# A change to a kernel

A Trainium2 kernel in raw Bass. Each change is traced through the code before it is run; then its result is given, and at the end why.

## The inputs

From the reference program:

~~~python
D_MODEL = 1024
BATCH = 1
SEQ = 512
DEPTH = 1
BRANCH_WIDTH = D_MODEL
N_BRANCH = 3
EPS = 1e-6
NEG_INF = -1e30
FORCED = 1e4
LRU_WIDTH = BRANCH_WIDTH
LRU_BLOCKS = 8
LRU_BLOCK = LRU_WIDTH // LRU_BLOCKS
CONV_WIDTH = 4
LRU_C = 8.0
NSA_HEADS = 16
NSA_KV_HEADS = 4
NSA_GROUP = NSA_HEADS // NSA_KV_HEADS
NSA_HEAD_DIM = BRANCH_WIDTH // NSA_HEADS
NSA_WIDTH = NSA_HEADS * NSA_HEAD_DIM
CMP_BLOCK = 32
CMP_STRIDE = 16
CMP_HIDDEN = 256
SLC_BLOCK = 64
SLC_TOP_N = 8
SLC_Q_BLOCK = 64
WINDOW = 256
Q_BLOCK = 128
GLA_HEADS = 4
GLA_KEY_WIDTH = D_MODEL // 2
GLA_VALUE_WIDTH = BRANCH_WIDTH
GLA_DK = GLA_KEY_WIDTH // GLA_HEADS
GLA_DV = GLA_VALUE_WIDTH // GLA_HEADS
GLA_GATE_RANK = 16
GLA_TAU = 16.0
GLA_CHUNK = 32
REL_BUCKETS = 32
REL_MAX_EXACT = 16
REL_MAX_DIST = 128
D_FF = -(-8 * D_MODEL // (3 * 256)) * 256
IN_WIDTH = sum(IN_SIZES)
DEPTH_2 = 2
N_MIXERS = 2
SSD_D_INNER = 2 * D_MODEL
SSD_HEAD_DIM = 64
SSD_N_HEADS = SSD_D_INNER // SSD_HEAD_DIM
SSD_N_GROUPS = 4
def setup_inputs(seed=0):
    out = dict(first_inputs(seed))
    for name, value in second_inputs(seed + 1).items():
        if name != "x":
            out[name + "_2"] = value
    return out
def setup_inputs(seed=0):
    import zlib
    import numpy as np
    out = dict(_drawn_inputs(seed))
    spreads = {}
    factors = {'lru_b_gates': 8.0,
     'ssd_conv_b_2': 8.0,
     'ssd_d_2': 8.0,
     'ssd_norm_w_2': 8.0,
     'moe_b_router_group_2': 8.0,
     'moe_b_router_expert_2': 7.078}
    for name, (base, spread) in spreads.items():
        noise = np.random.default_rng([zlib.crc32(name.encode()), seed]).standard_normal(out[name].shape)
        drawn = base * np.exp(spread * noise) if base else spread * noise
        out[name] = jnp.asarray(drawn.astype(out[name].dtype))
    for name, factor in factors.items():
        out[name] = (out[name] * factor).astype(out[name].dtype)
    return out
~~~

## The kernel

This version passes the check below. Parts that the changes do not touch are left out, as marked.

~~~python
from contextlib import ExitStack, contextmanager
import numpy as np
import concourse.bass as bass
from concourse import mybir
from concourse.bass import ds
F32 = mybir.dt.float32
F32R = mybir.dt.float32r
I32 = mybir.dt.int32
U32 = mybir.dt.uint32
ALU = mybir.AluOpType
ACT = mybir.ActivationFunctionType
AX = mybir.AxisListType.X
P = 128
S = 512
TT = S // P
D = 1024
KD = D // P
EPS = 1e-6
NEG = -1e30
C_LRU_X, C_LRU_G, C_Q, C_KV = 0, 1024, 2048, 3072
# ... lines 21 to 29 left out
CW = 256
class Settle:
    def __init__(self, eng, sem, base=0):
        self.eng, self.sem, self.base, self.n = eng, sem, base, 0
# ... lines 34 to 39 left out
def stage(nc, *names, also=()):
    sems = [nc.alloc_semaphore(f"{n}_{nc.next_id()}") for n in names]
    with nc.Block() as block:
        yield block, sems
    for sem in RESTING:
        nc.release_semaphore(sem)
    sems = [*sems, *also]
    for sem in sems:
        nc.gpsimd.sem_clear(sem)
    RESTING[:] = sems
class Opening:
    def __init__(self, nc, K, loads, words=2 * KD * P, units=1, ahead=True):
        self.loads, self.loaded = loads, [nc.alloc_semaphore(f"opening_{nc.next_id()}") for _ in loads]
        self.nc, self.K, self.words, self.landed, self.ahead = nc, K, words, 16 * units, ahead
    def begin(self, sp, slots=slice(None)):
        for load, loaded in zip(self.loads[slots], self.loaded[slots]):
# ... lines 56 to 68 left out
    K.opening = loads and Opening(nc, K, **loads)
# ... lines 70 to 76 left out
def opening_gated(K, load, units=2):
# ... lines 78 to 93 left out
    yield dict(opening_rows(K, A.ssd_w_out_2[0]), ahead=False)
    yield opening_columns(K, A.attn_w_qkv_2[0].rearrange("(k p) m -> p k m", p=P), 0, CW)
    yield dict(opening_rows(K, A.attn_w_o_2[0]), ahead=False)
def constants(nc, K):
    K.ident = nc.alloc_sbuf_tensor("ident", [P, P], F32)
    K.vec = nc.alloc_sbuf_tensor("vec", [P, 2, P], F32)
    K.vec_rows = nc.alloc_sbuf_tensor("vec_rows", [P, 2, P], F32)
def vcol(K, name, i=0, n=1):
    half, at = K.col[name]
    return K.vec[:, half, at + i:at + i + n]
def to_channels(nc, K, src, dst, n, scale=None, residues=False, sort=False):
# ... lines 105 to 152 left out
def product(nc, out, a, b, kt, first=0, total=None):
# ... lines 154 to 171 left out
        sb = lambda part, dims: aligned(mem, nc, f"cut_{nc.next_id()}_{part}", dims, F32R)
# ... lines 173 to 188 left out
        self.tiles, self.load, self.multiply, self.evacuate, self.loads, self.bank = tiles, load, multiply, evacuate, loads, bank
# ... lines 190 to 195 left out
def tokens_jobs(nc, w, x, kt, at, evacuate, bank=None):
    half = kt // 2
    wide = lambda slot: slot.rearrange("p (k b) c -> p k (b c)", b=2)
    def multiply(second):
        first = half if second else 0
# ... lines 201 to 208 left out
def tokens_job(nc, x, kt, load, evacuate, rows=lambda t: slice(t * P, (t + 1) * P), bank=None):
# ... lines 210 to 228 left out
def project(nc, K, kt, jobs, passes=1, lead=(), beside=Beside(), begin=True, round_next=True):
# ... lines 230 to 236 left out
    first = 1 if lead else 0
# ... lines 238 to 265 left out
        cut = Cut(mem, K, nc, [P, 2, kt, CW])
# ... lines 267 to 336 left out
        self.nc, self.K, self.o = nc, K, o
# ... lines 338 to 348 left out
def project_model(nc, K, w, kt, x, tail, fresh=None, begin=True, row_scale=None, cut_at=None, slots=None):
# ... lines 350 to 452 left out
        last = nc.tensor.transpose(K.banks[:, (8 * t + k) * P:(8 * t + k + 1) * P], src[:, k * P:(k + 1) * P], K.ident[:, :])
# ... lines 454 to 461 left out
class ResidualTail:
    names = ("g_loaded", "squared", "meaned", "rooted", "inverted", "scaled", "added", "squared2", "meaned2", "rooted2", "inverted2", "normed",
             "turned", "rounded", "split")
    def __init__(self, mem, nc, K, g_row, g_next=None, term=None, junk=None):
        sb = lambda n, s: mem.enter_context(nc.sbuf_tensor(f"rn_{n}_{nc.next_id()}", s, F32))
        self.nc, self.K, self.g_row, self.g_next = nc, K, g_row, g_next
# ... lines 468 to 479 left out
    def scalar(self, act, done):
        g_loaded, squared, meaned, rooted, inverted, scaled, added, squared2, meaned2, rooted2, inverted2, normed, turned, rounded, split = self.sems
        nc, K, stat = self.nc, self.K, self.stat
        for step in range(TT + 3):
# ... lines 484 to 502 left out
            if 2 <= step < TT + 2:
                t = step - 2
                act.wait_ge(turned, t + 1)
                nc.scalar.activation(tile_columns(K.hT.hi, t), turned_tile(K, t), ACT.Copy).then_inc(rounded, 1)
    def vector(self, dve, done):
        g_loaded, squared, meaned, rooted, inverted, scaled, added, squared2, meaned2, rooted2, inverted2, normed, turned, rounded, split = self.sems
        nc, K, stat = self.nc, self.K, self.stat
        for step in range(TT + 3):
            if step < TT:
                t = step
                dve.wait_ge(squared, t + 1)
                nc.vector.tensor_scalar(stat[:, 0, 1, t:t + 1], stat[:, 0, 0, t:t + 1], 1.0 / D, EPS, ALU.mult, ALU.add).then_inc(meaned, 1)
# ... lines 515 to 526 left out
            if self.g_next is not None and 1 <= step <= TT:
                t = step - 1
                dve.wait_ge(squared2, t + 1)
                nc.vector.tensor_scalar(stat[:, 1, 1, t:t + 1], stat[:, 1, 0, t:t + 1], 1.0 / D, EPS, ALU.mult, ALU.add).then_inc(meaned2, 1)
# ... lines 531 to 535 left out
            if step >= 3:
                t = step - 3
                dve.wait_ge(rounded, t + 1)
                nc.vector.tensor_tensor(tile_columns(K.hT.lo, t), turned_tile(K, t), tile_columns(K.hT.hi, t).bitcast(F32), ALU.subtract).then_inc(split, 1)
    on_pool = None
    def tensor(self, pe):
        g_loaded, squared, meaned, rooted, inverted, scaled, added, squared2, meaned2, rooted2, inverted2, normed, turned, rounded, split = self.sems
        for t in range(TT):
# ... lines 544 to 546 left out
            if self.g_next is None:
                pe.wait_ge(added, t + 1)
                turn_tile(self.nc, self.K, self.K.x[:, t, :], t).then_inc(turned, 1)
            else:
                pe.wait_ge(normed, t + 1)
# ... lines 552 to 557 stand in the diff
        words = KD * (EG + NE)
        first = K.ahead_at - 3 * 4 * words
        at = lambda n, part, dtype: nc.alloc_sbuf_tensor_at(f"router{layer}_{part}", [P, KD, EG + NE], dtype, offset=first + 4 * n * words)
# ... lines 561 to 571 stand in the diff
        nc.gpsimd.tensor_copy(cut.hi[:, :, :], self.whole[:, :, :]).then_inc(self.rounded, 1)
        pool.wait_ge(self.rounded, 1)
        nc.gpsimd.tensor_tensor(cut.lo[:, :, :], self.whole[:, :, :], cut.hi[:, :, :].bitcast(F32), ALU.subtract).then_inc(self.is_split, 1)
    def logits(self, x, u):
# ... lines 576 to 580 left out
class LayerNormTail:
    names = ("g_loaded", "mixed", "centred", "squared", "varied", "rooted", "inverted", "shifted", "normed", "turned", "rounded", "split")
    def __init__(self, mem, nc, K, g_row, b_row, dst, sort=False, router=None):
        self.router, self.on_pool = router, router and router.split
        sb = lambda n, s: mem.enter_context(nc.sbuf_tensor(f"ln_{n}_{nc.next_id()}", s, F32))
        self.nc, self.K, self.g_row, self.b_row, self.dst, self.sort = nc, K, g_row, b_row, dst, sort
# ... lines 587 to 596 left out
        K = self.K
# ... lines 598 to 600 left out
    def vector(self, dve, done):
        g_loaded, mixed, centred, squared, varied, rooted, inverted, shifted, normed, turned, rounded, split = self.sems
        nc, K = self.nc, self.K
        for step in range(TT + 3):
            if step < TT:
# ... lines 606 to 608 left out
                nc.vector.tensor_scalar(self.mean[:, t:t + 1], self.total[:, t:t + 1], -1.0 / D, None, ALU.mult).then_inc(centred, 1)
            if 1 <= step <= TT:
                t = step - 1
                dve.wait_ge(squared, t + 1)
                nc.vector.tensor_scalar(self.var[:, t:t + 1], self.square[:, t:t + 1], 1.0 / D, LN_EPS, ALU.mult, ALU.add).then_inc(varied, 1)
# ... lines 614 to 623 left out
            if step >= 3 and isinstance(self.dst, Pair):
                t = step - 3
                dve.wait_ge(rounded, t + 1)
# ... lines 627 to 634 left out
    def scalar(self, act, done):
        g_loaded, mixed, centred, squared, varied, rooted, inverted, shifted, normed, turned, rounded, split = self.sems
        nc, K = self.nc, self.K
        for step in range(TT + 2):
# ... lines 639 to 642 left out
            if step < TT:
# ... lines 644 to 647 left out
                nc.scalar.activation(self.junk[:, :], K.x[:, t, :], ACT.Square, bias=self.mean[:, t:t + 1], accum_out=self.square[:, t:t + 1]).then_inc(squared, 1)
            if 2 <= step < TT + 2 and self.dst is not None:
# ... lines 650 to 655 left out
                last.then_inc(rounded, 1)
    def tensor(self, pe):
# ... lines 658 to 664 left out
        if self.router:
            pe.wait_ge(self.router.is_split, 1)
# ... lines 667 to 678 left out
class RecurrentUnit(Beside):
# ... lines 680 to 684 left out
        sb = lambda n, shape: mem.enter_context(nc.sbuf_tensor(f"lru_{n}", shape, F32))
        self.nc, self.K, self.A, self.xa, self.wg, self.gi, self.y = nc, K, A, xa, wg, gi, y
# ... lines 687 to 706 left out
    def scalar_before(self, act, c):
        nc, K, sp8, u = self.nc, self.K, self.sp8, self.u
        if c == 0:
            act.wait_ge(self.on("zeroed"), 1)
            for n in range(KD):
                nc.scalar.activation(self.xc[:, n, :], self.xa[:, n, 0:S], ACT.Identity, scale=vcol(K, "conv_w", n),
                                     bias=vcol(K, "conv_b", n)).then_inc(self.on("opened"), 1)
# ... lines 714 to 722 left out
    def scalar_after(self, act, c):
        nc, K, sp8, r = self.nc, self.K, self.sp8, self.r
        if c in (1, 2):
            for j in range((c - 1) * KD, c * KD):
                act.wait_ge(self.on("gate_products"), j + 1)
                nc.scalar.activation((r if c == 1 else self.gi)[:, j % KD, :], K.bank[self.BANKS[j % 4]], ACT.Sigmoid,
                                     bias=vcol(K, "lru_b", j)).then_inc(self.on("gated"), 1)
# ... lines 730 to 751 left out
        nc, K, xa, xc = self.nc, self.K, self.xa, self.xc
# ... lines 753 to 801 left out
GW = 640
N_CMP = 31
HD = 64
def entry(nc, K, A):
    rows = K.vec_rows
# ... lines 807 to 811 left out
    K.col = {}
    for half, group in enumerate(parts):
# ... lines 814 to 817 left out
    K.bias_rows = nc.dram_tensor("bias_rows", (16, GW), F32, kind="Internal").ap()
    oh_dram = nc.inline_tensor(rel_bias_constants(), name="bucket_onehot").ap()
    cuts = ((0, S), (S, GW))
    with ExitStack() as mem:
        sb = lambda n, s: mem.enter_context(nc.sbuf_tensor(f"in_{n}", s, F32))
        oh, table, bias = sb("bucket_oh", [33, GW]), sb("rel_table33", [33, 16]), sb("bias_sb", [16, GW])
        h, junk, stat = sb("h", [P, TT, D]), sb("sq", [P, 2, D]), sb("stat", [P, 3, TT])
        with stage(nc, "loaded", "table_loaded", "zeroed", "table_set", "ident_set", "vec_turned", "biased", "copied", "bias_stored",
# ... lines 826 to 844 left out
            def _(pool):
# ... lines 846 to 848 left out
                nc.gpsimd.affine_select(out=K.ident[:, :], in_=K.ident[:, :], compare_op=ALU.not_equal, fill=1.0,
                                        base=0, pattern=[[-1, P]], channel_multiplier=1).then_inc(ident_set, 1)
# ... lines 851 to 916 left out
class CompressionTables(Beside):
    J = 16
    HJ = J // 2
    def __init__(self, nc, K, A, w, spare, offset):
        self.nc, self.K, self.A, self.w = nc, K, A, w
        J, HJ, NC16 = self.J, self.HJ, S // 16
        def at(name, shape, dtype=F32):
# ... lines 924 to 928 left out
        last = at("w1", [P, HJ, 256])
        first = by_unit(K.x[:, :, :].rearrange("p t d -> p (t d)"))
# ... lines 931 to 935 left out
        self.cut = Names()
        self.cut.hi, self.cut.lo = at("cut_hi", [P, KD, LR.stop], F32R), at("cut_lo", [P, KD, LR.stop], F32R)
# ... lines 938 to 943 left out
        A, w = self.A, self.w
# ... lines 945 to 947 left out
        for kind in range(2):
# ... lines 949 to 952 left out
def compressed_and_gates(nc, K, A, src, kcT, vc, gate, bias, T):
    J, HJ, NC16 = T.J, T.HJ, S // 16
    w1, w2, pos, offsets, withpos, hid, cut = T.w1, T.w2, T.pos, T.offsets, T.withpos, T.hid, T.cut
    with stage(nc, "turned", "vec_step", "moved", "added", "products", "acted", "outputs", "stored", "bias_loaded",
# ... lines 957 to 965 left out
        def _(pool):
# ... lines 967 to 969 left out
            nc.gpsimd.affine_select(out=T.far[:, :], in_=T.far[:, :], compare_op=ALU.is_gt, fill=NEG, base=1 - P,
                                    pattern=[[1, P]], channel_multiplier=1).then_inc(far_set, 1)
# ... lines 972 to 1056 left out
        sb = lambda n, s: mem.enter_context(nc.sbuf_tensor(n, s, F32))
# ... lines 1058 to 1081 left out
        bias = sb("nsa_bias", [P, 2, 8, S + P])
# ... lines 1083 to 1111 left out
        sb = lambda n, s: mem.enter_context(nc.sbuf_tensor(f"at_{n}", s, F32))
# ... lines 1113 to 1305 left out
        before, after, whole = self.factors[:, 0], self.factors[:, 1], self.factors[:, 2, :, :, 0]
# ... lines 1307 to 1335 left out
        sb = lambda n, s: mem.enter_context(nc.sbuf_tensor(f"gla_{n}", s, F32))
# ... lines 1337 to 1349 left out
        project(nc, K, KD, jobs, beside=AcrossChunks(nc, qt, ke, decay, factors, q_from_start, k_to_end, q_last, k_first), round_next=False)
# ... lines 1351 to 1512 left out
        sb = lambda n, shape: mem.enter_context(nc.sbuf_tensor(f"glak_{n}", shape, F32))
        self.nc, self.K, self.A, self.qt, self.kt, self.ke, self.decay = nc, K, A, qt, kt, ke, decay
# ... lines 1515 to 1530 left out
        nc, K, b, e, la = self.nc, self.K, self.b, self.e, self.la
# ... lines 1532 to 1554 left out
        nc, K, b, e, la = self.nc, self.K, self.b, self.e, self.la
# ... lines 1556 to 1584 left out
def gated(nc, K, tiles, load, n_loads, x_gate, x_value, func, combine, n_combine, fresh=None):
# ... lines 1586 to 1588 left out
        cut = Cut(mem, K, nc, [P, 2, 2, KD, P])
# ... lines 1590 to 1714 left out
SG, SE, SP, SN = 4, 8, 64, 128
# ... lines 1716 to 1720 left out
        sb = lambda n, s: mem.enter_context(nc.sbuf_tensor(f"dt_{n}", s, F32))
        vec = sb("vec", [SH, 4])
        cut = Pair(mem, nc, "dt_cut", [P, KD, SH])
        e, dt, ecs, keep = (K.raw[0:SH, i * S:(i + 1) * S] for i in range(4))
        wdt = K.raw[:, 4 * S:4 * S + KD * SH].rearrange("p (k h) -> p k h", h=SH)
        bank = lambda k: K.bank[2 + k % RING]
# ... lines 1727 to 1800 left out
class Convolution(Beside):
# ... lines 1802 to 1804 left out
        self.nc, self.K, self.xbc, self.acc = nc, K, xbc, acc
        self.n_tiles = xbc.shape[1]
    def scalar_before(self, act, c):
# ... lines 1808 to 1812 left out
        for q in range(self.GROUP):
            n = c * self.GROUP + q
            self.nc.scalar.activation(self.acc[:, q, :], self.xbc[:, n, 0:S], ACT.Identity, scale=vcol(self.K, "ssd_conv_w", n),
                                      bias=vcol(self.K, "ssd_conv_b", n)).then_inc(opened, 1)
# ... lines 1817 to 1840 left out
        sb = lambda n, s: mem.enter_context(nc.sbuf_tensor(f"ssd_{n}", s, F32))
# ... lines 1842 to 1868 left out
def ssd_scan(nc, K, A, xbc, xtok, z, rows, yT):
    UNITS = [(t, g) for t in range(TT) for g in range(SG)]
    N = len(UNITS)
    GWID = SE * SP
    LAST = TT - 1
    with ExitStack() as mem:
        sb = lambda n, s: mem.enter_context(nc.sbuf_tensor(f"scan_{n}", s, F32))
# ... lines 1876 to 1887 left out
        with stage(nc, "loaded", "masked", "eps_set", "walled", "spread", "exped", "mixed", "scaled", "skipped", "produced", "decayed", "offset", "inner_added",
# ... lines 1889 to 1897 left out
            def _(pool):
# ... lines 1899 to 1901 left out
                nc.gpsimd.affine_select(out=far[:, :], in_=far[:, :], compare_op=ALU.is_ge, fill=-NEG, base=0,
                                        pattern=[[1, P]], channel_multiplier=-1).then_inc(masked, 1)
# ... lines 1904 to 1978 left out
            def channel_tiles(part, u):
                t, g = UNITS[u]
                first = g * (GWID // P)
                return part.homes[first // KD][:, first % KD:first % KD + GWID // P, t * P:(t + 1) * P]
            @block.scalar
            def _(act):
                def exponentials(u):
# ... lines 1986 to 1992 left out
                    for e in range(SE):
                        last = nc.scalar.activation(dec[:, u % 2, e, :], spread_bank[:, e * P:(e + 1) * P], ACT.Exp, scale=-1.0,
                                                    bias=rows[:, 0, t, g * SE + e:g * SE + e + 1])
                    last.then_inc(exped, 1)
                def normalize(u):
# ... lines 1998 to 2003 left out
                    nc.scalar.activation(ss[:, 1, u:u + 1], ss[:, 0, u:u + 1], ACT.Ln, scale=1.0 / GWID, bias=eps[:, :]).then_inc(logged, 1)
# ... lines 2005 to 2008 left out
                def round_high(u):
                    act.wait_ge(turned, u + 1)
                    nc.scalar.activation(channel_tiles(yT.hi, u), turn_banks[u % 2].rearrange("p (k j) -> p k j", j=P), ACT.Copy).then_inc(rounded, 1)
# ... lines 2012 to 2020 left out
            def _(dve):
# ... lines 2022 to 2024 left out
                def gather(u):
# ... lines 2026 to 2035 left out
                    nc.vector.tensor_tensor(heads(y), heads(off_bank[:, :]), per_head(rows[:, 3, t, heads_of(g)]), ALU.mult).then_inc(offset, 1)
# ... lines 2037 to 2040 left out
                    dve.wait_ge(offset, u - SG + 1)
                    dve.wait_ge(inner_added, u - SG + 1)
                    nc.vector.tensor_tensor(y, y, skip[:, :], ALU.add).then_inc(summed, 1)
                def split_low(u):
                    dve.wait_ge(rounded, u + 1)
# ... lines 2046 to 2049 left out
                nc.vector.tensor_copy(one[:, :], K.ident[:, :]).then_inc(walled, 1)
# ... lines 2051 to 2057 left out
EG, EE, NE = 4, 8, 32
HID = 512
KH = HID // P
ER = 64
MORE = S // ER - 1
NOV = 16
NB = NE + NOV
# ... lines 2065 to 2067 left out
ABSENT = 8 * S
# ... lines 2069 to 2073 left out
class ExpertSlots:
    WORDS = 6 * WN
    def __init__(self, nc, K, A, layer):
        self.base = nc.sbuf_base
# ... lines 2078 to 2083 left out
        self.loaded = [[nc.alloc_semaphore(f"w_loaded{layer}_{s}_{which}") for which in range(3)] for s in range(3)]
# ... lines 2085 to 2088 left out
def moe(nc, K, A, layer, tail):
    with ExitStack() as mem:
        sb = lambda n, s, dt=F32: mem.enter_context(nc.sbuf_tensor(f"moe{layer}_{n}", s, dt))
        at = nc.sbuf_base
        assert at == K.slots.base
        sb("slots", [P, K.slots.WORDS])
# ... lines 2095 to 2102 stand in the diff
        K.picked = [nc.alloc_semaphore(f"picked{layer}_{n}") for n in range(2 * TT)]
        picked = nc.alloc_sbuf_tensor_at(f"picked{layer}", [P, 2, TT, D], F32, offset=at)
        K.tail_junk = nc.alloc_sbuf_tensor_at(f"tail_junk{layer}", [P, D], F32, offset=at + 4 * 2 * TT * D)
        K.w_loaded = K.slots.loaded
# ... lines 2107 to 2117 stand in the diff
        iota_r, first_row, steps = sb("iota_r", [P, 2 * ER]), sb("first_row", [P, NE]), sb("steps", [P, MORE])
        g4, e4 = sb("g4", [P, TT, 3, EG]), sb("e4", [P, TT, EG])
        el, cand = sb("el", [P, TT, NE]), sb("cand", [P, TT, NE])
        oh = sb("oh", [P, 3, TT, NE])
# ... lines 2122 to 2127 left out
        beyond, half = sb("beyond", [P, 1]), sb("half", [P, 1])
        absent = sb("absent", [P, NB])
        row, block_of = sb("row", [P, 2, TT], U32), sb("block", [P, 2, TT], U32)
        row_oh, block_oh = sb("row_oh", [P, 2, TT, 2 * ER]), sb("block_oh", [P, 2, TT, NB])
        MX, EX, SM, GI, GW1, M1, I1, M2, I2, DN, T1, T2 = range(12)
        col = lambda i: st[:, i, :]
        wide = lambda i, n: st[:, i, :].unsqueeze(2).broadcast_to([P, TT, n])
        first_rank, first_oh = sb("first_rank", [P, TT, FIRST]), sb("first_oh", [P, TT, FIRST, ER])
# ... lines 2136 to 2156 stand in the diff
                nc.gpsimd.memset(ones[:, :], 1.0).then_inc(made, 1)
                pool.wait_ge(made, 2)
                nc.gpsimd.affine_select(out=before[:, :], in_=before[:, :], compare_op=ALU.is_gt, fill=0.0, base=0,
# ... lines 2160 to 2169 stand in the diff
                    nc.gpsimd.memset(y[:, s, :], 0.0).then_inc(cleared, 1)
                nc.gpsimd.memset(to[:, :], ABSENT).then_inc(cleared, 1)
                pool.wait_ge(cleared, 3)
                for s in range(2):
                    store_rows(nc, K, y, to, s)
            @block.tensor
            def _(pe):
# ... lines 2177 to 2182 left out
                def turn(e):
                    for k in range(KD):
                        for half, rows in halves:
                            last = nc.tensor.matmul(turned_bank[e][rows, k * ER:(k + 1) * ER], token_rows[rows, e, k:HID:KD], K.ident[rows, rows],
                                                    start=True, stop=True)
                    return last
                pe.wait_ge(biased, 1)
# ... lines 2190 to 2196 stand in the diff
                    for b in range(t + 1):
                        nc.tensor.matmul(K.bank[1][:, t * NE:(t + 1) * NE], (before if b == t else ones)[:, :], oh[:, 2, b, :],
                                         start=(b == 0), stop=(b == t))
                for b in range(TT):
                    last = nc.tensor.matmul(K.bank[1][:, TT * NE:(TT + 1) * NE], ones[:, :], oh[:, 2, b, :], start=(b == 0), stop=(b == TT - 1))
                last.then_inc(counted, 1)
                keep_running(nc, K, 6)
                pe.wait_ge(dealt, 1)
                gather(0, range(TT)).then_inc(first_gathered, 1)
                gather(1, range(1))
                pe.wait_ge(rows_kept, 1)
                turn(0).then_inc(first_turned, 1)
                gather(1, range(1, 2))
                pe.wait_ge(first_kept, 1)
# ... lines 2211 to 2216 left out
                last.then_inc(first_gate_up, 1)
                gather(1, range(2, TT)).then_inc(first_gathered, 1)
                pe.wait_ge(placed, 1)
                for n in range(2 * TT):
                    last = nc.tensor.matmul(K.bank[2][:, 0:NB], row_oh[:, n // TT, n % TT, :], block_oh[:, n // TT, n % TT, :],
                                            start=(n == 0), stop=(n == 2 * TT - 1))
# ... lines 2223 to 2236 stand in the diff
                    act.wait_ge(first_turned, e + 1)
                    nc.scalar.activation(xT[:, e, :], turned_bank[e], ACT.Copy).then_inc(first_kept, 1)
            @block.vector
            def _(dve):
                done = Settle(dve, vec_step)
                def first_equal(values, best, iota, n, scratch, index, out):
                    shape = [P, TT, n]
                    done(nc.vector.tensor_tensor(scratch, values, wide(best, n), ALU.is_equal))
                    done(nc.vector.tensor_scalar(scratch, scratch, -FAR_INDEX, FAR_INDEX, ALU.mult, ALU.add))
                    done(nc.vector.tensor_tensor(scratch, scratch, iota[:, 0:n].unsqueeze(1).broadcast_to(shape), ALU.add))
# ... lines 2247 to 2253 stand in the diff
                gl = lg[:, :, 0:EG]
                done(nc.vector.tensor_reduce(col(MX), gl, AX, ALU.max))
                nc.vector.tensor_tensor(g4[:, :, 0, :], gl, wide(MX, EG), ALU.subtract).then_inc(asked, 1)
                first_equal(gl, MX, iota_e, EG, g4[:, :, 2, :], GI, e4[:, :, :])
# ... lines 2258 to 2280 left out
                nc.vector.tensor_tensor(first_oh[:, :, :, :], iota_r[:, :].rearrange("p (e r) -> p e r", e=FIRST).unsqueeze(1).broadcast_to([P, TT, FIRST, ER]),
                                        first_rank[:, :, :].unsqueeze(3).broadcast_to([P, TT, FIRST, ER]), ALU.is_equal).then_inc(dealt, 1)
# ... lines 2283 to 2309 left out
                last.then_inc(placed, 1)
# ... lines 2311 to 2318 left out
                for less in range(2, 5):
                    done(nc.vector.tensor_scalar(pairs[:, less - 1:less], npairs[:, :], 2.0, float(NE - less), ALU.mult, ALU.add))
                done(nc.vector.tensor_scalar(pairs[:, 4:5], npairs[:, :], float(NE // 2 - 1), None, ALU.add))
                done(nc.vector.memset(idx[:, NB:NB + 2], ABSENT))
# ... lines 2323 to 2329 stand in the diff
        nc.tensor.matmul(K.bank[bank][:, 0:P], K.ident[:, :], K.ident[:, :], start=True, stop=True)
def store_rows(nc, K, y, to, s):
    nc.gpsimd.indirect_dma_start(out=K.y_rows, out_offset=bass.IndirectOffsetOnAxis(ap=to[:, s:s + 1], axis=0),
                                 in_=y[:, s, :], in_offset=None, bounds_check=4 * S - 1, oob_is_err=False).then_inc(K.y_stored[s], 16)
def moe_experts(nc, K, A, layer, expert, pairs, idx, place, raw, x, y, to, xT, weight, picked, tail):
# ... lines 2335 to 2341 stand in the diff
        tail = tail(mem)
        with stage(nc, "named", "asked", "x_turned", "x_kept", "gate_up_ready", "gate_done", "h_ready", "h_turned", "h_kept", "down_ready", "y_kept",
                   "directed", "x_scaled", "summed", "out_stored", *tail.names) as (
                block, (named, asked, x_turned, x_kept, gate_up_ready, gate_done, h_ready, h_turned, h_kept, down_ready, y_kept, directed,
                        x_scaled, summed, out_stored, *tail.sems)):
            normed = tail.sems[8]
            def mix(dve, t, done):
                if t == 0:
                    dve.wait_ge(x_scaled, 1)
                dve.wait_ge(K.picked[2 * t], 16)
                nc.vector.scalar_tensor_tensor(out=K.x[:, t, :], in0=picked[:, 0, t, :], scalar=weight[:, 0, t:t + 1], in1=K.x[:, t, :],
                                               op0=ALU.mult, op1=ALU.add).then_inc(summed, 1)
                dve.wait_ge(K.picked[2 * t + 1], 16)
# ... lines 2355 to 2358 left out
            w_loaded, x_loaded, y_stored = K.w_loaded, K.x_gathered, K.y_stored
# ... lines 2360 to 2368 left out
            def _(sp):
# ... lines 2370 to 2372 left out
                def first(b):
# ... lines 2374 to 2398 left out
                            w_loaded[1 + part][which], 16)
                load(named(but_two), 0, DOWN, down_ready, but_three)
                load(named(n * 2 - 1), 1, DOWN, down_ready, but_two)
                tail.loads(sp)
# ... lines 2403 to 2413 stand in the diff
                    for t in range(TT):
                        sp.wait_ge(normed, t + 1)
                        sp.dma_start(K.out[t * P:(t + 1) * P, :], K.x[:, t, :]).then_inc(out_stored, 16)
                    sp.wait_ge(out_stored, 16 * TT)
            @block.gpsimd
            def _(pool):
                def gather(s, b):
                    nc.gpsimd.tensor_copy(col[:, s:s + 1], idx[:, ds(b, 1)]).then_inc(named, 1)
                    pool.wait_ge(named, b - FIRST + 1)
# ... lines 2423 to 2446 stand in the diff
                pool.sem_inc(asked, 1)
                if K.opening:
                    K.opening.round_pool(pool)
            @block.tensor
            def _(pe):
                def turn_x(s, i):
# ... lines 2453 to 2459 stand in the diff
                    pe.wait_ge(w_loaded[slot][GATE], loaded)
                    pe.wait_ge(w_loaded[slot][UP], loaded)
                    for k in range(KD):
                        for which, rows in ((GATE, left), (UP, right)):
# ... lines 2464 to 2482 left out
                def down(s, b, slot, loaded):
                    pe.wait_ge(h_kept, b + 1)
                    pe.wait_ge(w_loaded[slot][DOWN], loaded)
                    pe.wait_ge(y_kept, b + 1)
# ... lines 2487 to 2491 left out
                pe.sem_inc(y_kept, 2)
# ... lines 2493 to 2528 left out
            def _(act):
                def keep_x(s, b):
                    act.wait_ge(x_turned, b + 1)
                    nc.scalar.activation(xT[:, s, :], TX[:, :], ACT.Copy).then_inc(x_kept, 1)
                def make_gate(s, b):
                    act.wait_ge(gate_up_ready, b + 1)
                    nc.scalar.activation(gate[:, s, :], GU[s][left, :], ACT.Silu).then_inc(gate_done, 1)
                def keep_h(s, b):
                    act.wait_ge(h_turned, b + 1)
                    nc.scalar.activation(hT[:, s, :], HB[:, 0:KH * ER], ACT.Copy).then_inc(h_kept, 1)
                def store(s, i, b):
                    act.wait_ge(down_ready, b + 1)
                    act.wait_ge(y_stored[s], i * 16 + 16)
                    nc.scalar.activation(y[:, s, :], DB[s][:, :], ACT.Copy).then_inc(y_kept, 1)
# ... lines 2543 to 2561 left out
            def _(dve):
                nc.vector.tensor_scalar(K.x[:, :, :], K.x[:, :, :], ALPHA, None, ALU.mult).then_inc(x_scaled, 1)
                with dve.Fori(0, pairs_used(dve)) as i:
                    for s in range(2):
                        b = i * 2 + s
                        dve.wait_ge(gate_done, b + 1)
                        nc.vector.tensor_tensor(h[:, s, :], gate[:, s, :], GU[s][right, :], ALU.mult).then_inc(h_ready, 1)
# ... lines 2569 to 2573 left out
    half = ROPE // 2
    inv = (500000.0 ** (-np.arange(0, ROPE, 2, dtype=np.float32) / ROPE)).astype(np.float32)
    sign, freq = np.ones((P, 1), np.float32), np.zeros((P, 1), np.float32)
    for base in (0, HD):
# ... lines 2578 to 2586 left out
class Rotation(Beside):
# ... lines 2588 to 2591 left out
        self.nc, self.K, self.A, self.turn, self.posi, self.scratch = nc, K, A, turn, posi, scratch
# ... lines 2593 to 2614 left out
    def angles(self, dve, k):
        const_loaded, posed, vec_step, reduced, taken, cleared = self.sems[:6]
# ... lines 2617 to 2631 left out
        done = self.done
# ... lines 2633 to 2703 left out
        sb = lambda n, s: mem.enter_context(nc.sbuf_tensor(f"ar_{n}", s, F32))
# ... lines 2705 to 2823 left out
    def norm(layer, n, dst, sort=False):
        return lambda mem: LayerNormTail(mem, nc, K, A.ln_g_2[layer, n], A.ln_b_2[layer, n], dst, sort, None if n else K.router)
    for layer, mixer in enumerate((ssd, attention)):
        K.router, K.tail_junk, K.slots = Router(nc, K, A, layer), None, ExpertSlots(nc, K, A, layer)
        mixer(nc, K, A, norm(layer, 0, K.hT))
        moe(nc, K, A, layer, norm(layer, 1, None if layer else K.hT, sort=True))
def program(nc, A, out):
# ... lines 2831 to 2838 left out
    K.y_rows = nc.dram_tensor("y_rows", (2 * 2 * S, HID), F32, kind="Internal").ap()
# ... lines 2840 to 2893 left out
~~~

## The check

Each version is built for the chip and then run in the instruction-level simulator with its race detector on. The run must end, and the outputs must be finite and agree with the reference within bounds. A version can fail by a data race, a semaphore race, a deadlock, NaN or inf, wrong values, a read of memory that it has not written, or a refusal by the build. The simulator fills memory that was never written with NaN and refuses most reads of bytes that still belong to an earlier tile.

## Change 1, to the kernel above

~~~diff
--- before.py
+++ after.py
@@ -552,6 +552,7 @@
                 turn_tile(self.nc, self.K, self.term[:, t, :], t).then_inc(turned, 1)
         pe.wait_ge(split, 1)
         keep_running(self.nc, self.K, BEHIND_TILES, 0)
+ROUTER_BIAS = 64
 class Router:
     def __init__(self, nc, K, A, layer):
         self.nc, self.K, self.A, self.layer = nc, K, A, layer
@@ -561,11 +562,16 @@
         self.whole = at(0, "whole", F32)
         self.cut = Names()
         self.cut.hi, self.cut.lo = at(1, "hi", F32R), at(2, "lo", F32R)
-        self.loaded, self.rounded, self.is_split = (nc.alloc_semaphore(f"router{layer}_{n}") for n in ("loaded", "rounded", "is_split"))
+        self.bias = nc.alloc_sbuf_tensor_at(f"router{layer}_bias", [EG + NE, 1], F32, offset=first - ROUTER_BIAS)
+        self.loaded, self.rounded, self.is_split, self.bias_loaded = (
+            nc.alloc_semaphore(f"router{layer}_{n}") for n in ("loaded", "rounded", "is_split", "bias_loaded"))
     def loads(self, sp):
         A, layer = self.A, self.layer
         sp.dma_start(self.whole[:, :, 0:EG], A.moe_w_router_group_2[layer].rearrange("(k p) m -> p k m", p=P)).then_inc(self.loaded, 16)
         sp.dma_start(self.whole[:, :, EG:], A.moe_w_router_expert_2[layer].rearrange("(k p) m -> p k m", p=P)).then_inc(self.loaded, 16)
+        column = lambda x: bass.AP(x.tensor, x.offset, [[1, int(np.prod(x.shape))], [1, 1]])
+        sp.dma_start(self.bias[0:EG, :], column(A.moe_b_router_group_2[layer])).then_inc(self.bias_loaded, 16)
+        sp.dma_start(self.bias[EG:, :], column(A.moe_b_router_expert_2[layer])).then_inc(self.bias_loaded, 16)
     def split(self, pool):
         nc, cut = self.nc, self.cut
         pool.wait_ge(self.loaded, 32)
@@ -2095,8 +2101,8 @@
         weight = sb("weight", [P, 2, TT])
         expert = sb("expert", [1, NB], I32)
         pairs = sb("pairs", [1, 5], I32)
-        idx, place = sb("idx", [ER, NB + 2], U32), sb("place", [P, NB], U32)
-        x, y, to = sb("x", [ER, 2, D]), sb("y", [P, 2, HID]), sb("to", [P, 2], U32)
+        idx, place = sb("idx", [P, NB + 2], U32), sb("place", [P, NB], U32)
+        x, y, to = sb("x", [P, 2, HID]), sb("y", [P, 2, HID]), sb("to", [P, 2], U32)
         xT = sb("xT", [P, 2, KD * ER])
         K.y_stored = [nc.alloc_semaphore(f"y_stored{layer}_{s}") for s in range(2)]
         K.x_gathered = [nc.alloc_semaphore(f"x_gathered{layer}_{s}") for s in range(2)]
@@ -2107,11 +2113,10 @@
         moe_route(nc, K, A, layer, weight, expert, pairs, idx, place, K.slots.raw, x, y, to, xT)
         moe_experts(nc, K, A, layer, expert, pairs, idx, place, K.slots.raw, x, y, to, xT, weight, picked, tail)
 def moe_route(nc, K, A, layer, weight, expert, pairs, idx, place, raw, x, y, to, xT):
-    K.x_rows = nc.dram_tensor(f"x_rows{layer}", (S, D), F32, kind="Internal").ap()
+    K.x_rows = nc.dram_tensor(f"x_rows{layer}", (2 * S, HID), F32, kind="Internal").ap()
     with ExitStack() as mem:
         sb = lambda n, s, dt=F32: mem.enter_context(nc.sbuf_tensor(f"rt{layer}_{n}", s, dt))
         NL = EG + NE
-        br = sb("b", [NL, 1])
         lgT, lg = sb("logitT", [NL, S]), sb("logit", [P, TT, NL])
         before, ones = sb("before", [P, P]), sb("ones", [P, P])
         iota_e, iota_b, iota_t = sb("iota_e", [P, NE]), sb("iota_b", [P, NB]), sb("iota_t", [P, 2, TT])
@@ -2136,21 +2141,20 @@
         token_rows = nc.alloc_sbuf_tensor_at(f"token_rows{layer}", [P, FIRST, HID], F32, offset=K.ahead_at)
         gathered_bank, turned_bank = (K.bank[3], K.bank[6]), K.bank[4:6]
         halves = ((0, slice(0, ER)), (1, slice(ER, 2 * ER)))
-        with stage(nc, "dealt", "first_gathered", "rows_kept", "first_turned", "first_kept", "first_gate_up", "loaded", "made", "biased", "logits", "vec_step",
+        with stage(nc, "dealt", "first_gathered", "rows_kept", "first_turned", "first_kept", "first_gate_up", "made", "biased", "logits", "vec_step",
                    "asked", "exped", "counted", "x_stored", "placed", "listed", "cleared") as (
-                block, (dealt, first_gathered, rows_kept, first_turned, first_kept, first_gate_up, loaded, made, biased, logits, vec_step,
+                block, (dealt, first_gathered, rows_kept, first_turned, first_kept, first_gate_up, made, biased, logits, vec_step,
                         asked, exped, counted, x_stored, placed, listed, cleared)):
             @block.sync
             def _(sp):
-                column = lambda x: bass.AP(x.tensor, x.offset, [[1, int(np.prod(x.shape))], [1, 1]])
-                sp.dma_start(br[0:EG, :], column(A.moe_b_router_group_2[layer])).then_inc(loaded, 16)
-                sp.dma_start(br[EG:NL, :], column(A.moe_b_router_expert_2[layer])).then_inc(loaded, 16)
-                sp.dma_start(K.x_rows.rearrange("(t p) d -> p t d", p=P), K.x[:, :, :]).then_inc(x_stored, 16)
+                for half in range(2):
+                    sp.dma_start(K.x_rows[half * S:(half + 1) * S, :].rearrange("(t p) c -> p t c", p=P),
+                                 K.x[:, :, half * HID:(half + 1) * HID]).then_inc(x_stored, 16)
                 K.slots.load(sp, 1, 1, (DOWN,))
                 K.slots.load(sp, 2, 2, (GATE, UP, DOWN))
                 sp.wait_ge(first_gate_up, 1)
                 K.slots.load(sp, 0, 3, (GATE, UP))
-                sp.wait_ge(x_stored, 16)
+                sp.wait_ge(x_stored, 32)
             @block.gpsimd
             def _(pool):
                 nc.gpsimd.memset(before[:, :], 1.0).then_inc(made, 1)
@@ -2160,10 +2164,11 @@
                                         pattern=[[1, P]], channel_multiplier=-1).then_inc(made, 1)
                 nc.gpsimd.iota(iota_e[:, :], pattern=[[1, NE]], base=0, channel_multiplier=0, allow_small_or_imprecise_dtypes=True).then_inc(made, 1)
                 nc.gpsimd.iota(iota_b[:, :], pattern=[[1, NB]], base=0, channel_multiplier=0, allow_small_or_imprecise_dtypes=True).then_inc(made, 1)
-                nc.gpsimd.iota(iota_t[:, :], pattern=[[S, 2], [P, TT]], base=1, channel_multiplier=1, allow_small_or_imprecise_dtypes=True).then_inc(made, 1)
+                nc.gpsimd.iota(iota_t[:, :], pattern=[[2 * S, 2], [P, TT]], base=1, channel_multiplier=1, allow_small_or_imprecise_dtypes=True).then_inc(made, 1)
                 nc.gpsimd.iota(beyond[:, :], pattern=[[0, 1]], base=ABSENT, channel_multiplier=1, allow_small_or_imprecise_dtypes=True).then_inc(made, 1)
                 nc.gpsimd.iota(iota_r[:, :], pattern=[[0, 2], [1, ER]], base=0, channel_multiplier=0, allow_small_or_imprecise_dtypes=True).then_inc(made, 1)
                 nc.gpsimd.iota(first_row[:, :], pattern=[[ER, NE]], base=0, channel_multiplier=0, allow_small_or_imprecise_dtypes=True).then_inc(made, 1)
+                pool.wait_ge(placed, 1)
                 nc.gpsimd.iota(steps[:, :], pattern=[[ER, MORE]], base=ER, channel_multiplier=0, allow_small_or_imprecise_dtypes=True).then_inc(made, 1)
                 for s in range(2):
                     nc.gpsimd.memset(x[:, s, :], 0.0)
@@ -2190,7 +2195,7 @@
                 for t in range(TT):
                     last = nc.tensor.transpose(K.bank[3][:, t * NL:(t + 1) * NL], lgT[:, t * P:(t + 1) * P], K.ident[0:NL, 0:NL])
                 last.then_inc(logits, 1)
-                keep_running(nc, K, 26)
+                keep_running(nc, K, 34)
                 pe.wait_ge(made, 10)
                 pe.wait_ge(asked, 2)
                 for t in range(TT):
@@ -2223,14 +2228,16 @@
                 last.then_inc(listed, 1)
                 pe.wait_ge(rows_kept, 2)
                 turn(1).then_inc(first_turned, 1)
+                keep_running(nc, K, 8)
             @block.scalar
             def _(act):
-                act.wait_ge(loaded, 32)
-                nc.scalar.activation(lgT[:, :], K.bank[0][0:NL, :], ACT.Identity, bias=br[:, :]).then_inc(biased, 1)
+                act.wait_ge(K.router.bias_loaded, 32)
+                nc.scalar.activation(lgT[:, :], K.bank[0][0:NL, :], ACT.Identity, bias=K.router.bias[:, :]).then_inc(biased, 1)
                 act.wait_ge(asked, 1)
                 nc.scalar.activation(g4[:, :, 1, :], g4[:, :, 0, :], ACT.Exp).then_inc(exped, 1)
                 act.wait_ge(asked, 2)
                 nc.scalar.activation(col(EX), col(T1), ACT.Exp).then_inc(exped, 1)
+                nc.scalar.activation(g4[:, :, 1, :], g4[:, :, 0, :], ACT.Silu)
                 for e in range(FIRST):
                     act.wait_ge(first_gathered, e + 1)
                     nc.scalar.activation(token_rows[:, e], gathered_bank[e], ACT.Copy).then_inc(rows_kept, 1)
@@ -2247,7 +2254,7 @@
                     done(nc.vector.tensor_reduce(col(index), scratch, AX, ALU.min))
                     done(nc.vector.tensor_tensor(out, wide(index, n), iota[:, 0:n].unsqueeze(1).broadcast_to(shape), ALU.is_equal))
                 nc.vector.memset(half[0:ER, :], -1.0)
-                done(nc.vector.memset(half[ER:, :], 2.0 * S - 1.0))
+                done(nc.vector.memset(half[ER:, :], S - 1.0))
                 dve.wait_ge(logits, 1)
                 dve.wait_ge(made, 10)
                 done(nc.vector.tensor_copy(lg[:, :, :], K.bank[3][:, 0:TT * NL].rearrange("p (t n) -> p t n", t=TT)))
@@ -2323,7 +2330,7 @@
                 dve.wait_ge(listed, 1)
                 done(nc.vector.tensor_scalar(absent[:, :], K.bank[2][:, 0:NB], 0.5, beyond[:, :], ALU.is_lt, ALU.mult))
                 done(nc.vector.scalar_tensor_tensor(out=place[:, :], in0=K.bank[2][:, 0:NB], scalar=half[:, :], in1=absent[:, :], op0=ALU.add, op1=ALU.add))
-                done(nc.vector.tensor_scalar(idx[:, 0:NB], place[0:ER, :], ABSENT + S - 1, None, ALU.bitwise_and))
+                done(nc.vector.tensor_scalar(idx[:, 0:NB], place[:, :], ABSENT + 2 * S - 1, None, ALU.bitwise_and))
 BETWEEN_TILES, BEHIND_TILES = 8, 12
 def keep_running(nc, K, n, bank=7):
     for _ in range(n):
@@ -2335,7 +2342,7 @@
     weights_d = expert_weights(A, layer)
     with ExitStack() as mem:
         sb = lambda n, s, dt=F32: mem.enter_context(nc.sbuf_tensor(f"ex{layer}_{n}", s, dt))
-        col = sb("col", [ER, 2], U32)
+        col = sb("col", [P, 2], U32)
         gate, h, hT = sb("gate", [ER, 2, HID]), sb("h", [ER, 2, HID]), sb("hT", [P, 2, KH * ER])
         GU, DB, TX, HB = K.bank[0:2], K.bank[2:4], K.bank[4], K.bank[5]
         left, right = slice(0, ER), slice(ER, 2 * ER)
@@ -2403,11 +2410,11 @@
                 for s in range(2):
                     sp.wait_ge(y_stored[s], n * 16 + 16)
                 sp.sem_inc(asked, 1)
-                rows = K.y_rows.rearrange("(h q) c -> q h c", h=2)
+                rows = K.y_rows.rearrange("(k h q) c -> k q h c", k=2, h=2)
                 for t in range(TT):
                     for k in range(2):
                         sp.dma_start(picked[:, k, t, :].rearrange("p (h c) -> p h c", h=2),
-                                     rows[k * S + t * P:k * S + (t + 1) * P]).then_inc(K.picked[2 * t + k], 16)
+                                     rows[k, t * P:(t + 1) * P]).then_inc(K.picked[2 * t + k], 16)
                 if K.opening:
                     K.opening.begin(sp)
                 if tail.dst is None:
@@ -2423,24 +2430,25 @@
                     pool.sem_inc(asked, 1)
                     nc.gpsimd.indirect_dma_start(out=x[:, s, :], out_offset=None, in_=K.x_rows,
                                                  in_offset=bass.IndirectOffsetOnAxis(ap=col[:, s:s + 1], axis=0),
-                                                 bounds_check=S - 1, oob_is_err=False).then_inc(x_loaded[s], 16)
-                def scatter(s, b):
-                    pool.wait_ge(y_kept, b + 3)
+                                                 bounds_check=2 * S - 1, oob_is_err=False).then_inc(x_loaded[s], 16)
+                def scatter(s, i, b):
+                    pool.wait_ge(y_stored[s], i * 16 + 16)
                     nc.gpsimd.tensor_copy(to[:, s:s + 1], place[:, ds(b, 1)]).then_inc(directed, 1)
                     pool.wait_ge(directed, b + 1)
+                    pool.wait_ge(y_kept, b + 3)
                     pool.sem_inc(asked, 1)
                     store_rows(nc, K, y, to, s)
                 for s in range(2):
                     gather(s, FIRST + s)
                 for s in range(2):
-                    scatter(s, s)
+                    scatter(s, 0, s)
                 n = pairs_used(pool)
                 with pool.Fori(1, n) as i:
                     for s in range(2):
                         pool.wait_ge(x_turned, i * 2 + s + 1)
                         pool.sem_inc(asked, 1)
                         gather(s, i * 2 + s + 2)
-                        scatter(s, i * 2 + s)
+                        scatter(s, i, i * 2 + s)
                 pool.wait_ge(x_loaded[1], n * 16)
                 for s in range(2):
                     pool.wait_ge(y_stored[s], n * 16 + 16)
@@ -2453,7 +2461,8 @@
                     pe.wait_ge(x_loaded[s], i * 16)
                     pe.sem_inc(asked, 1)
                     for k in range(KD):
-                        last = nc.tensor.transpose(TX[:, k * ER:(k + 1) * ER], x[:, s, k:D:KD], K.ident[0:ER, 0:ER])
+                        for rows in (left, right):
+                            last = nc.tensor.matmul(TX[rows, k * ER:(k + 1) * ER], x[rows, s, k:HID:KD], K.ident[rows, rows], start=True, stop=True)
                     last.then_inc(x_turned, 1)
                 def gate_up(s, i, slot, loaded):
                     pe.wait_ge(x_kept, i * 2 + s + 1)
~~~

### Trace

1. Inventory, in diff order.
- Router: new `self.bias` [36, 1] at `first - 64`, new semaphore `bias_loaded`, two more DMAs in `loads`.
- `moe`: `idx` goes from [ER, NB+2] to [P, NB+2]; `x` from [ER, 2, D] to [P, 2, HID].
- `K.x_rows` becomes (2S, HID); `br` is dropped.
- Route stage: `loaded` is dropped; the store of `K.x` becomes two DMAs on `x_stored`, and the wait goes from 16 to 32.
- Pool: the stride of `iota_t` goes from S to 2S; `pool.wait_ge(placed, 1)` now stands before the `steps` iota.
- PE: `keep_running` 34 instead of 26, plus 8 at the end.
- ACT: the bias comes from the router; a Silu is added after the second Exp.
- DVE: upper `half` becomes S - 1; the `idx` mask becomes ABSENT + 2S - 1 on 128 partitions.
- Experts: `col` [P, 2]; `picked` reads `rows[k, ...]`; the gather bound is 2S - 1; `scatter` takes `i` and waits in a new order; `turn_x` uses two matmuls per k.

2. Bias tile. `moe_b_router_group_2` fills partitions 0 to 3 and the expert bias fills 4 to 35, each DMA adding 16 to `bias_loaded`. ACT waits for 32, so both have landed in full. One fp32 per partition needs 4 bytes of the 64 reserved. Whether another tenant holds the bytes below `first` is decided in left-out allocations, so nothing is claimed there. `loaded` left the stage list together with its only printed wait, `act.wait_ge(loaded, 32)`, and both of its increments.

3. Row numbering. With S = 512, `iota_t` is 1024k + 128t + p + 1. Lower `half` is -1, giving 1024k + token; upper is 511, giving 1024k + 512 + token. Does the reader agree? `"(k h q) c -> k q h c"` places row k·1024 + h·512 + q, which matches. The mask 4096 + 1023 drops the bit for k and leaves h·512 + token, which is how `x_rows` was stored: half 0 in rows 0 to 511, half 1 in rows 512 to 1023. An absent entry keeps bit 4096, above the bound 1023, and is skipped. Numbers agree.

4. Transposition of `x`. For k = 0 the left matmul takes `x[0:64, s, 0:512:8]`, 64 columns, into TX partitions 0 to 63, channels 8j. The right one takes partitions 64 to 127, which hold channels 512 and up, into TX partitions 64 to 127, channels 512 + 8j = 8(64 + j). The old transpose put channel k + 8m on partition m, so the layout is kept. The operands start at 0 and 64, allowed tile positions, and each output starts at the partition of its column tile. The two matmuls use different row tiles, but their outputs lie in different quadrants of the bank, whereas the measured collision was in one bank × quadrant.

5. `scatter`. First trip, i = 0: `y_stored[s]` must reach 16, which the `store_rows` calls of the routing stage supply. In the loop at i = 1 it must reach 32, which the scatter of trip 0 supplies. At the last trip i = n - 1 the need is 16n, supplied by the scatter before it. The rewrite of `to` therefore follows completion of the DMA that read it. `y_kept` at b + 3 comes after, so `y` is ready before the store. The order is sound.

6. Now the added Pool wait. What does `made` count? The printed increments on Pool, in order:
- memset `before`: 1
- memset `ones`: 2
- affine_select: 3
- `iota_e`: 4
- `iota_b`: 5
- `iota_t`: 6
- `beyond`: 7
- `iota_r`: 8
- `first_row`: 9
- `steps`: 10

The new line `pool.wait_ge(placed, 1)` sits between the ninth and the tenth. While Pool is held there, `made` stands at 9.

7. Who raises `placed`? The printed increment is `last.then_inc(placed, 1)` inside the vector block. That block, before anything else of substance, runs the two memsets of `half`, then `dve.wait_ge(logits, 1)`, then `dve.wait_ge(made, 10)`. The wait comes before the copy of `lg`, before `asked`, before `dealt`, and so before `placed`. DVE needs 10 and sees 9; Pool needs `placed` 1 and sees 0.

8. Can something else break the cycle? A tenth increment of `made` from another engine would. The ACT and sync bodies in the diff contain none. The tensor block has left-out lines before `def turn`, but PE itself does `pe.wait_ge(made, 10)`, and the old total of Pool's increments is exactly 10 without help. Nor does PE move `placed`: its only printed use of it is the wait `pe.wait_ge(placed, 1)`, which stands behind its own wait for `made` 10. The semaphores of a stage are cleared with `sem_clear` when it ends, so no earlier stage leaves a count in `made`. The Pool queue runs its wait before the iota behind it, so `steps` cannot slip past.

9. What else stops with it. ACT waits for `asked` 1, which DVE raises only after `lg`. PE is held at `made` 10. Sync is held at `first_gate_up` 1, which PE raises after `dealt` and the first expert work. The block never ends, in layer 0 already.

10. Remaining places. The Silu writes `g4[:, :, 1, :]` over the first Exp's result, with no increment. Its readers on DVE are in left-out lines, so whether `asked` 2 comes after the last read is not printed; in any case it lies behind `asked`, never reached. The Silu input `g4[:, :, 0, :]` is written before `asked` 1. The extra `keep_running` matmuls go to bank 7 and touch nothing named here. The growth of `idx` and `col` is in partitions, not in bytes per partition, and `x` shrinks from 8 KiB to 4 KiB per partition.

11. Weighing. The row arithmetic, the matmul pairs and the scatter waits all hold by the printed lines. The bytes below `first` and the Silu's readers stay open, as possibilities only. The cycle is certain on every schedule: Pool holds the tenth `made` behind `placed`, and DVE holds `placed` behind the tenth `made`. The forecast is that the run stops in the first routing stage with its engines waiting on each other.

Verdict before the run: it deadlocks (chance of passing: 3 in 100).

### Result

The version deadlocked.

~~~text
DeadlockException: Deadlock detected!
simulate(): machine quiescent with 27 timeline(s) still parked — deadlock:
  core 0 I-12108: parked on SemWait { wait: SyncWait { sync_type: semaphore, id: 100, ant_name: Some("first_gate_up_12086"), wait_mode: sem_ge_imm, wait_value: Some(1), wait_reg: None }, receive_overhead_ns: 0 }
  core 0 I-12124: parked on SemWait { wait: SyncWait { sync_type: semaphore, id: 104, ant_name: Some("placed_12095"), wait_mode: sem_ge_imm, wait_value: Some(1), wait_reg: None }, receive_overhead_ns: 35 }
  core 0 I-12179: parked on SemWait { wait: SyncWait { sync_type: semaphore, id: 101, ant_name: Some("made_12087"), wait_mode: sem_ge_imm, wait_value: Some(10), wait_reg: None }, receive_overhead_ns: 12 }
  core 0 I-12292: parked on SemWait { wait: SyncWait { sync_type: semaphore, id: 137, ant_name: Some("asked_12091"), wait_mode: sem_ge_imm, wait_value: Some(1), wait_reg: None }, receive_overhead_ns: 8 }
[cut]
~~~

## Trying a fix

Steps 6 to 8 found this cycle. I-12124 is parked on `placed_12095` for 1: Pool's new wait before the `steps` iota. I-12179 is parked on `made_12087` for 10, the increment behind that wait. I-12108 (`first_gate_up`) and I-12292 (`asked`) follow. The message is cut.

~~~diff
--- before.py
+++ after.py
@@ -2169,6 +2169,6 @@
                 nc.gpsimd.iota(iota_r[:, :], pattern=[[0, 2], [1, ER]], base=0, channel_multiplier=0, allow_small_or_imprecise_dtypes=True).then_inc(made, 1)
                 nc.gpsimd.iota(first_row[:, :], pattern=[[ER, NE]], base=0, channel_multiplier=0, allow_small_or_imprecise_dtypes=True).then_inc(made, 1)
+                nc.gpsimd.iota(steps[:, :], pattern=[[ER, MORE]], base=ER, channel_multiplier=0, allow_small_or_imprecise_dtypes=True).then_inc(made, 1)
                 pool.wait_ge(placed, 1)
-                nc.gpsimd.iota(steps[:, :], pattern=[[ER, MORE]], base=ER, channel_multiplier=0, allow_small_or_imprecise_dtypes=True).then_inc(made, 1)
                 for s in range(2):
                     nc.gpsimd.memset(x[:, s, :], 0.0)
~~~

The tenth `made` now comes before the wait, so DVE and PE can go on to `placed`. The memsets of `x`, `y` and `to` still stay behind it, as the change intended; nothing printed ahead of `placed` needs `cleared`. Risks that the deadlock may have hidden are the bias bytes below `first`, the Silu over `g4[:, :, 1, :]` with its left-out readers, and the new row layout. They make a pass likely, not certain. Chance of passing: 85 in 100.

The patched version passed the check.

The run confirms that Pool's tenth `made` ahead of the wait ends the deadlock. The patch cures the fault and adds no order. It gives up only the holding back of the `steps` iota; the memsets of `x`, `y` and `to` still wait for `placed`. Neither the Silu nor the bias address was tested alone, and the patched version was not run on a chip. No other printed wait needs the same mend.

## Why change 1 failed

The deciding rule comes from the code: an increment issued behind a wait cannot help to satisfy that wait. Before the change, Pool's only printed wait ahead of the tenth increment was `pool.wait_ge(made, 2)`, which its own two memsets satisfied. A chip would hang too, since each engine runs its own stream in order and the Trainium skill's page "Debugging Trainium Hangs" lists unsatisfiable semaphore waits as a cause (not run).

The trace in hindsight. The forecast was right, and steps 6 and 7 decided it. Step 3 is false in one place: "An absent entry keeps bit 4096". On partition 0 `beyond` is 4096 and `half` is -1, so `place` is 4095, and 4095 masked with 5119 gives 1023, which is within the bound 1023, so that row is gathered. The store still drops it, as 4095 exceeds `4 * S - 1` = 2047. The patched version has this as well.

Step 8 could not see the left-out tensor lines; the parked wait on `made` 10 settles that no tenth increment came. The bytes below `first` and the readers of the Silu's output stay unseen. Both edits stand in the patched version, so its pass shows no fault there, in the simulator only.

To carry over. When a wait is inserted in one engine's queue, count the increments left behind it and check whether the engine that must satisfy the wait first needs one of them, directly or through another engine.
